# A change to a kernel

A Trainium2 kernel in raw Bass. Each change is traced through the code before it is run; then its result is given, and at the end why.

## The inputs

From the reference program:

~~~python
D_MODEL = 1024
BATCH = 1
SEQ = 512
DEPTH = 1
CONV_WIDTH = 512
CONV_KERNEL = 31
N_HEADS = 8
QK_NOPE_DIM = 64
QK_ROPE_DIM = 32
V_HEAD_DIM = 64
Q_LORA_RANK = 384
KV_LORA_RANK = 256
ROPE_THETA = 10000.0
Q_BLOCK = 128
QK_HEAD_DIM = QK_NOPE_DIM + QK_ROPE_DIM
MLA_WIDTH = N_HEADS * V_HEAD_DIM
D_FF = 2816
FFN_KERNEL = 3
N_BRANCHES = 2
NORM_EPS = 1e-6
IN_SPLITS = (2 * CONV_WIDTH, Q_LORA_RANK, KV_LORA_RANK, QK_ROPE_DIM, N_BRANCHES * D_MODEL)
D_IN = 2 * CONV_WIDTH + Q_LORA_RANK + KV_LORA_RANK + QK_ROPE_DIM + N_BRANCHES * D_MODEL
ATT_HEADS = 8
ATT_HEAD_DIM = 128
KV_LATENT = 256
IDX_HEADS = 8
IDX_DIM = 64
TOPK_MAX = 256
ATT_SCALE = ATT_HEAD_DIM ** -0.5
INDEX_SCALE = (IDX_HEADS ** -0.5) * (IDX_DIM ** -0.5)
DN_HEADS = 8
DN_DK = 128
DN_DV = 128
CONV_WIDTH_2 = 4
CHUNK = 64
N_GROUPS = 4
EXPERTS_PER_GROUP = 8
N_EXPERTS = N_GROUPS * EXPERTS_PER_GROUP
EXPERT_TOPK = 2
EXPERT_FF = 512
MOE_BLOCK = 128
LN_EPS = 1e-5
RMS_EPS = 1e-6
N_IN = sum(COL_SIZES)
def setup_inputs(seed=0):
    out = dict(first_inputs(seed))
    for name, value in second_inputs(seed + 1).items():
        if name != "x":
            out[name + "_2"] = value
    return out
def setup_inputs(seed=0):
    import zlib
    import numpy as np
    out = dict(_drawn_inputs(seed))
    spreads = {}
    factors = {'norm1_g': 4.662,
     'conv_dw_b': 3.056,
     'conv_ln_g': 4.217,
     'conv_ln_b': 4.872,
     'b_conv_out': 3.364,
     'q_norm_g': 8.0,
     'kv_norm_g': 8.0,
     'norm2_g': 3.224,
     'ffn_dw_b': 3.06,
     'b_ada_2': 3.941,
     'kv_norm_g_2': 8.0,
     'dn_norm_g_2': 26.552}
    for name, (base, spread) in spreads.items():
        noise = np.random.default_rng([zlib.crc32(name.encode()), seed]).standard_normal(out[name].shape)
        drawn = base * np.exp(spread * noise) if base else spread * noise
        out[name] = jnp.asarray(drawn.astype(out[name].dtype))
    for name, factor in factors.items():
        out[name] = (out[name] * factor).astype(out[name].dtype)
    return out
~~~

## The kernel

This version passes the check below. Parts that the changes do not touch are left out, as marked.

~~~python
from contextlib import ExitStack
import numpy as np
import concourse.bass as bass
from concourse import mybir
ACT = mybir.ActivationFunctionType
ALU = mybir.AluOpType
AX = mybir.AxisListType
F32 = mybir.dt.float32
I32 = mybir.dt.int32
U32 = mybir.dt.uint32
P = 128
S = 512
TT = S // P
D = 1024
DT = D // P
CW, CK = 512, 31
CT = CW // P
HPAD = CK // 2
H1, NOPE, ROPE, VD = 8, 64, 32, 64
QR, KVR = 384, 256
FF = 2816
FT = FF // P
RING = 4
CHUNK = 32
BANKS = 8
EPS = 1e-6
TWO_PI = 2.0 * np.pi
class Plan:
    def __init__(self):
        self.blocks = []
        self.jobs = []
        self.number = {}
        self.emptied = {}
        self.count = {"act": 0, "dve": 0}
        self.first = {}
        self.last_user = {}
    def weights(self, blocks):
        at = len(self.blocks)
        self.blocks += blocks
        return at
    def align(self, n):
        while len(self.blocks) % CHUNK + n > CHUNK:
            self.blocks.append(None)
# ... lines 44 to 58 left out
def column_blocks(weight, rows, cols):
    return [(weight, k, cols) for k in range(rows // P)]
def span(a, n=P):
    return ("cols", a, n)
def make_plan():
    p = Plan()
    plan_first(p)
    plan_second(p)
    while len(p.blocks) % CHUNK:
        p.blocks.append(None)
    return p
# ... lines 70 to 150 left out
def experts_array(inputs):
    gate, up = inputs["w_gate_2"][0], inputs["w_up_2"][0]
    half = EF // 2
    both = np.concatenate([gate[:, :, :half], up[:, :, :half], gate[:, :, half:], up[:, :, half:]], axis=2)
    out = np.zeros((NE, 3, P, CHUNK * P), np.float32)
    for i, (w, tiles) in enumerate(((both[:, :D // 2], 4), (both[:, D // 2:], 4), (inputs["w_down_2"][0], 4))):
        out[:, i] = w.reshape(NE, tiles, P, -1).transpose(0, 2, 1, 3).reshape(NE, P, -1)
    return out
def stream_array(inputs, plan):
    n = len(plan.blocks) // CHUNK
    out = np.zeros((n, P, CHUNK, P), np.float32)
    for i, b in enumerate(plan.blocks):
        if b is not None:
            out[i // CHUNK, :, i % CHUNK] = block_array(inputs, b)
    return out.reshape(n, P, CHUNK * P)
def columns(a, tiles):
    return a.reshape(tiles, P).T
VECS = {}
def vec_layout():
    at = 0
    for name, n in (("norm1_g", 8), ("conv_dw_w", CT * CK), ("conv_dw_b", CT), ("conv_ln_g", CT),
                    ("conv_ln_b", CT), ("b_conv_out", 8), ("q_norm_g", 3), ("kv_norm_g", 2),
                    ("norm2_g", 8), ("ffn_dw_w", 2 * FT * 3), ("ffn_dw_b", 2 * FT),
                    ("norm_f_g", 8), ("freq", 1), ("phase", 1), ("turn", 1),
                    ("b_ada_2", 48), ("kv_norm_g_2", 2), ("conv_w_2", 24 * 4),
                    ("dn_norm_g_2", 1), ("ln_g_2", 8), ("ln_b_2", 8)):
        VECS[name] = (at, n)
        at += n
    return at
NVEC = vec_layout()
def vec_array(inputs):
    out = np.zeros((P, NVEC), np.float32)
    def put(name, a):
        at, n = VECS[name]
        out[:, at:at + n] = a
    def flat(name):
        return inputs[name].reshape(inputs[name].shape[-1])
# ... lines 188 to 205 left out
class Core:
    def __init__(self, nc, ctx, plan, args):
# ... lines 208 to 210 left out
        self.ps = ctx.enter_context(nc.psum_tensor("banks", [P, BANKS, 512], F32))
# ... lines 212 to 216 left out
        self.arena = self.sb("arena", [P, ARENA])
# ... lines 218 to 221 left out
        rows = nc.dram_tensor("expert_rows", [NB * SLOTS, D], F32, kind="Internal").ap()
        results = nc.dram_tensor("expert_results", [NB * SLOTS, D], F32, kind="Internal").ap()
        self.x_spill = nc.dram_tensor("first_result", [P, TT, D], F32, kind="Internal").ap()
        self.mod_rows = nc.dram_tensor("modulation_rows", [6, D], F32, kind="Internal").ap()
        self.y_spill = nc.dram_tensor("attention_result", [P, DT, S], F32, kind="Internal").ap()
# ... lines 227 to 229 left out
    def sb(self, name, shape, dt=F32):
        return self.ctx.enter_context(self.nc.sbuf_tensor(name, shape, dt))
    def sem(self, name):
        if name not in self.sems:
            self.sems[name] = self.ctx.enter_context(self.nc.semaphore(name))
        return self.sems[name]
    def vec(self, name, i=0):
        at = VECS[name][0] + i
        return self.vecs[:, at:at + 1]
    def view(self, at, *shape):
        n = int(np.prod(shape))
        assert at + n <= ARENA, (at, n)
        v = self.arena[:, at:at + n]
        if len(shape) == 2:
            return v.rearrange("p (a b) -> p a b", a=shape[0])
        if len(shape) == 3:
            return v.rearrange("p (a b c) -> p a b c", a=shape[0], b=shape[1])
        return v
    def bank(self, name, i):
        return self.ps[:, self.plan.number[name, i] % BANKS, :]
    def reused(self, name, i):
        return self.plan.number[name, i] >= BANKS
    def bank_free(self, name, i):
        return self.put_away(*self.plan.jobs[self.plan.number[name, i] - BANKS][:2])
    def finished(self, name, i):
        return self.sem("job_done"), self.plan.number[name, i] + 1
    def put_away(self, name, i):
        who, value = self.plan.emptied[name, i]
        return self.sem("emptied_" + who), value
    def landed(self, at):
        n = at // CHUNK
        return self.sem(f"weights{n % RING}"), 16 * (n // RING + 1)
    def weight(self, at, n=1):
        o = at % CHUNK * P
        return self.ring[:, at // CHUNK % RING, o:o + n * P]
    def emptied(self, who, name, i):
        self.given[who] += 1
        assert self.plan.emptied[name, i] == (who, self.given[who]), (name, i, who)
        return self.sem("emptied_" + who)
ARENA = 34936 + 64
X_, H_, BIG_ = 0, 4096, 8192
U_ = BIG_ + FT * S
CV_ = U_ + CT * (S + CK - 1)
C_ = CV_ + CT * S
SQ_ = C_ + 3072
RS_ = SQ_ + 4 * S
TAB_ = RS_ + S
TMP_ = TAB_ + S
O_ = TMP_ + 6 * S
SM_ = O_ + 2048
def load_weights(c, sp):
    for n in range(len(c.plan.blocks) // CHUNK):
        if n >= RING:
            sp.wait_ge(c.sem("job_done"), c.plan.last_user[n - RING] + 1)
        sp.dma_start(c.ring[:, n % RING, :], c.args["stream"][n]).then_inc(c.sem(f"weights{n % RING}"), 16)
# ... lines 285 to 294 left out
    def gemm(name, i, rhs, tiles, ready=None):
        if c.reused(name, i):
            pe.wait_ge(*c.bank_free(name, i))
        bank, at = c.bank(name, i), c.plan.first[name, i]
        for k in range(tiles):
            if k == 0 or (at + k) % CHUNK == 0:
                pe.wait_ge(*c.landed(at + k))
            if ready:
                pe.wait_ge(c.sem(ready), k + 1)
            m = pe.matmul(bank, c.weight(at + k), rhs(k), start=k == 0, stop=k == tiles - 1)
        m.then_inc(c.sem("job_done"), 1)
    def column_sum(name, k, tiles):
        if k == 0 and c.reused(name, 0):
            pe.wait_ge(*c.bank_free(name, 0))
        squares[0] += 1
        pe.wait_ge(c.sem("squares"), squares[0])
        m = pe.matmul(c.bank(name, 0), c.ones[:, :], sq[:, k % 4, :], start=k == 0, stop=k == tiles - 1)
        m.then_inc(c.sem("job_done") if k == tiles - 1 else sq_used, 1)
    def column_sums(name, tiles):
        for k in range(tiles):
            column_sum(name, k, tiles)
# ... lines 316 to 418 left out
    def squares(source, tiles, before=lambda k: None, tables=False):
        for k in range(tiles):
            if tables and k == tiles - 1:
                a.activation(nmax[:, 3:4], eps, ACT.Sqrt)
            before(k)
            if k >= 4:
                used[0] += 1
                a.wait_ge(c.sem("squares_used"), used[0])
            a.activation(sq[:, k % 4, :], source(k), ACT.Square).then_inc(c.sem("squares"), 1)
        used[0] += tiles - 1 - max(tiles - 4, 0)
    def root(name, width, out=None):
        a.wait_ge(*c.finished(name, 0))
        bank = c.bank(name, 0)
        a.activation(rstd if out is None else out, bank, ACT.Sqrt, bias=eps, scale=1.0 / width) \
            .then_inc(c.emptied("act", name, 0), 1)
# ... lines 434 to 556 left out
    def rows_times_root(out, source, gain, tiles, name, root):
        for k in range(tiles):
            v.scalar_tensor_tensor(out[:, k, :], source[:, k, :], c.vec(gain, k), root, ALU.mult, ALU.mult) \
                .then_inc(c.sem(name), 1)
# ... lines 561 to 607 left out
    def rotate(bank, out, scale):
        v.scalar_tensor_tensor(out[64:96], bank[64:96], scale, tab[64:96], ALU.mult, ALU.mult)
        m = v.scalar_tensor_tensor(tmp[64:96, 5, :], bank[96:P], scale, tab[96:P], ALU.mult, ALU.mult)
        return m
# ... lines 612 to 726 left out
def first_pool(c, g):
    kT, kr = c.view(BIG_ + 4096, H1, S), c.view(C_ + 5 * S, S)
    g.wait_ge(c.sem("kr_turned"), 1)
    for h in range(H1):
        g.tensor_copy(kT[64:96, h, :], kr[64:96]).then_inc(c.sem("kr_spread"), 1)
HA, AD = 8, 128
CKV = 256
IH, ID = 8, 64
TOPK = 128
ATT_SCALE = AD ** -0.5
INDEX_SCALE = IH ** -0.5 * ID ** -0.5
DH = 8
NE, NG, EG, EF = 32, 4, 8, 512
SLOTS = 64
OVER = 16
NB = NE + OVER
ALPHA = 2.0 ** 0.25
LN_EPS = 1e-5
SET_ASIDE = -1e30
FUTURE = -1e38
TAKEN = -3e38
C_QA = 0
C_CK = C_QA + HA * AD
C_QI = C_CK + CKV
C_KI = C_QI + IH * ID
C_WI = C_KI + ID
C_DN = C_WI + IH
C_A = C_DN + 3 * D
C_B = C_A + DH
C_Z = C_B + DH
C_G = C_Z + D
DC_ORDER = tuple(range(8, 16)) + tuple(range(8)) + tuple(range(16, 24))
BLK = 32
def decays_at(i):
    return {10: (0, 2), 11: (4, 6), 12: (1, 3), 13: (5, 7)}.get(i, ())
def queries_at(i):
    return {13: (0, 2), 14: (4, 6), 16: (1, 3), 17: (5, 7)}.get(i, ())
def turns_x(i):
    return i % 4 == 2 and i < HA * TT
def place(b):
    return b // 2 + 4 * (b % 2)
# ... lines 768 to 814 left out
    def merge_32(pair):
        for b in pair:
            p.job("P0", b, "dve")
        for b in pair:
            p.job("vt", b, "dve")
    def merge_32_done(pair):
        for b in pair:
            p.job("Y0", b, "act")
            p.job("X0", b, "dve")
    def merge_64(pair):
        for b in pair:
            p.job("P1", b, "dve")
        for b in pair:
            p.job("Y1", b, "act")
# ... lines 829 to 873 left out
QI_, KI_, CK_, MADD_ = B0, B0 + 2048, B0 + 2560, B0 + 3584
QA_, KH_, VH_ = B0 + 5632, B0 + 9728, B0 + 13824
Y_, YT_, PB_ = B0 + 17920, B0 + 19968, B0 + 24064
RS2_ = PB_ + 2048
Q_, K_, V_, BA_ = B0, B0 + 4096, B0 + 8192, B0 + 12288
QE_, ST_, MSK_ = BA_ + 8192, BA_ + 9216, BA_ + 10240
M_, QK_, W_ = X_, BA_, BA_ + 4096
# ... lines 881 to 884 left out
TP_ = MSK_
MASK_32, MASK_64, TRI, TRI_STRICT = 5, 6, 7, 8
GATE1_, GS_, BS_ = QE_, ST_, MSK_
AG_, AB_ = H_ + 2 * D, H_ + 3 * D
LN_S, MV_S, ROOT_S, RSTD_S = 0, 48, 56, 60
# ... lines 890 to 892 left out
SQ_S, SK_S, RK_S, BK_S, BV_S, SO_S = WI_S, ARAW_S, TMP_S, TMP2_S, NALOG_S, DTB_S
SMALL = 576
def squares_view(c, i):
    return c.view((W_ + 1024, W_ + 1536, QE_, QE_ + 512)[i % 4], S)
def decay_view(c, b):
    return c.view(V_ + 512 * place(b), S)
def tokens(small, at):
    return small[:, at:at + 32].rearrange("p (t h) -> p t h", t=TT)
def sums(c, pe, name, tiles, source, counted, squares, used=True):
    pe.wait_ge(*c.bank_free(name[0], name[1]))
    bank = c.bank(name[0], name[1])
    for k in range(tiles):
        squares[0] += 1
        pe.wait_ge(c.sem(counted), squares[0])
        m = pe.matmul(bank, c.ones[:, :], source(k), start=k == 0, stop=k == tiles - 1)
        m.then_inc(c.sem("job_done") if k == tiles - 1 else c.sem("squares2_used"), 1)
# ... lines 909 to 917 left out
    def gemm(name, i, rhs, tiles, ready=None):
        if c.reused(name, i):
            pe.wait_ge(*c.bank_free(name, i))
        bank, at = c.bank(name, i), c.plan.first[name, i]
        for k in range(tiles):
            if k == 0 or (at + k) % CHUNK == 0:
                pe.wait_ge(*c.landed(at + k))
            if ready:
                pe.wait_ge(c.sem(ready), k + 1)
            m = pe.matmul(bank, c.weight(at + k), rhs(k), start=k == 0, stop=k == tiles - 1)
        m.then_inc(c.sem("job_done"), 1)
# ... lines 929 to 1018 left out
    def heads(b):
        return range(4 * (b % 2), 4 * (b % 2) + 4)
    def each(name, b, f):
        pe.wait_ge(*c.bank_free(name, b))
        bank = c.bank(name, b)
        for j, hd in enumerate(heads(b)):
            m = f(bank[:, j * P:(j + 1) * P], j, hd)
        m.then_inc(done, 1)
    def mm(out, lhsT, rhs, start=True, stop=True):
        return pe.matmul(out, lhsT, rhs, start=start, stop=stop)
    def ts(b):
        return slice(b // 2 * P, b // 2 * P + P)
    def pairs(at, b):
        return c.view(at + 512 * (b % 2), 4, P)
    def solved(at, b):
        return c.view(at + 512 * b, 4, P)
# ... lines 1035 to 1062 left out
    def merge_32(pair):
        for b in pair:
            pe.wait_ge(c.sem("unit"), 2 * TT)
            pe.wait_ge(c.sem("expanded"), b + 1)
            each("P0", b, lambda o, j, hd: mm(o, solved(M_, b)[:, j, :], pairs(Y0_, b)[:, j, :]))
        for b in pair:
            pe.wait_ge(c.sem("qkv_silu"), 16 + 4 * (b % 2) + 4)
            each("vt", b, lambda o, j, hd: pe.transpose(o, v_[:, hd, ts(b)], c.ident[:, :]))
    def merge_32_done(pair):
        for b in pair:
            pe.wait_ge(*c.put_away("P0", b))
            each("Y0", b, lambda o, j, hd: mm(o, pairs(X0_, b)[:, j, :], pairs(PP_, b)[:, j, :]))
            each("X0", b, lambda o, j, hd: mm(o, pairs(PP_, b)[:, j, :], pairs(X0_, b)[:, j, :]))
    def merge_64(pair):
        for b in pair:
            pe.wait_ge(*c.put_away("Y0", b))
            each("P1", b, lambda o, j, hd: mm(o, solved(M_, b)[:, j, :], pairs(Y1_, b)[:, j, :]))
        for b in pair:
            pe.wait_ge(*c.put_away("X0", b))
            pe.wait_ge(*c.put_away("P1", b))
            each("Y1", b, lambda o, j, hd: mm(o, pairs(X1_, b)[:, j, :], pairs(PP_, b)[:, j, :]))
# ... lines 1084 to 1107 left out
            def out(o, j, hd):
                mm(o, q[:, hd, ts(b)], st[:, hd, :], stop=False)
                return mm(o, solved(QK_, b)[:, j, :], v_[:, hd, ts(b)], start=False)
# ... lines 1111 to 1130 left out
    def out_gemm(i):
        t, f = i // 2, i % 2
        pe.wait_ge(*c.bank_free("wo2", i))
        bank, at = c.bank("wo2", i), c.plan.first["wo2", i]
        for k in range(DT):
            if DT * k % CHUNK == 0:
                pe.wait_ge(*c.landed(at + DT * k))
            m = pe.matmul(bank, mg[:, k, t * P:(t + 1) * P], c.weight(at + DT * k + 4 * f, 4),
                          start=k == 0, stop=k == DT - 1)
        m.then_inc(done, 1)
    def turn_h3(t):
        for f in range(2):
            pe.wait_ge(*c.bank_free("ht", 2 * t + f))
            bank = c.bank("ht", 2 * t + f)
            pe.wait_ge(c.sem("h3"), 2 * t + f + 1)
            for g_ in range(4):
                k = 4 * f + g_
                m = pe.transpose(bank[:, g_ * P:(g_ + 1) * P], htok[:, t, k * P:(k + 1) * P], c.ident[:, :])
            m.then_inc(done, 1)
    def router(t):
        pe.wait_ge(*c.bank_free("rt", t))
        bank, turned = c.bank("rt", t), h3_turned(c, t)
        pe.wait_ge(c.sem("route_weights"), 16)
        for k in range(DT):
            if k % 4 == 0:
                pe.wait_ge(*c.put_away("ht", 2 * t + k // 4))
            m = pe.matmul(bank[:, 0:36], turned[:, k, :], c.route_w[:, k, :], start=k == 0, stop=k == DT - 1)
        m.then_inc(done, 1)
# ... lines 1159 to 1178 left out
def h3_turned(c, t):
    return c.view(H_ + t % 2 * D, DT, P)
# ... lines 1181 to 1188 left out
    sem = c.sem
    def put(name, i, out, func=ACT.Copy, cols=512, **kw):
        a.wait_ge(*c.finished(name, i))
        bank = c.bank(name, i)
        a.activation(out, bank[:, 0:cols], func, **kw).then_inc(c.emptied("act", name, i), 1)
# ... lines 1194 to 1259 left out
    def pairs(at, b):
        return c.view(at + 512 * (b % 2), S)
    def decay_exps(b):
        upper, lower = c.view(QK_ + 512 * b, S), c.view(A5_ + 512 * (place(b) % 2), S)
        a.wait_ge(c.sem("decays"), place(b) + 1)
        put("gb", b, decay_view(c, b), ACT.Exp)
        a.activation(upper, upper, ACT.Exp)
        a.activation(lower, lower, ACT.Exp, scale=-1.0).then_inc(sem("decay_exps"), 1)
    def compact(b):
        m = c.view(M_ + 512 * b, 4, P)
        out = c.view(AC_, BLK, 32).rearrange("p s h -> p h s")
        a.wait_ge(c.sem("unit"), place(b) + 1)
        for r in range(0, P, BLK):
            last = a.activation(out[r:r + BLK, 4 * b:4 * b + 4, :], m[r:r + BLK, :, r:r + BLK], ACT.Copy)
        last.then_inc(sem("compacted"), 1)
    def expand(b):
        a.wait_ge(c.sem("inverse"), 1)
        if b >= 2:
            a.wait_ge(*c.finished("X0", b - 2))
        for at, of in ((Y0_, YC_), (X0_, XC_)):
            out = c.view(at + 512 * (b % 2), 4, P)
            blocks = c.view(of, BLK, 32).rearrange("p s h -> p h s")
            for r in range(0, P, BLK):
                last = a.activation(out[r:r + BLK, :, r:r + BLK], blocks[r:r + BLK, 4 * b:4 * b + 4, :], ACT.Copy)
        last.then_inc(sem("expanded"), 1)
# ... lines 1285 to 1323 left out
    def merge_32_done(pair):
        for b in pair:
            put("Y0", b, pairs(Y1_, b))
    def merge_64(pair):
        for b in pair:
            put("Y1", b, pairs(Y1_, b))
# ... lines 1330 to 1374 left out
    def root(t):
        a.wait_ge(c.sem("var_known"), t + 1)
        a.activation(sm[:, ROOT_S + t:ROOT_S + t + 1], sm[:, MV_S + 2 * t + 1:MV_S + 2 * t + 2], ACT.Sqrt,
                     bias=c.cons[:, 1:2]).then_inc(sem("rooted"), 1)
    def put_h3(i):
        put("ht", i, c.view(H_ + i // 2 % 2 * D + i % 2 * 512, 512))
# ... lines 1381 to 1400 left out
    sm, sem = c.small, c.sem
# ... lines 1402 to 1488 left out
    def per_head(table, b):
        g0 = 4 * (b % 2)
        return tokens(sm, table)[:, b // 2, g0:g0 + 4].unsqueeze(2).to_broadcast([P, 4, P])
    def per_token(table, b, j):
        at = table + 8 * (b // 2) + 4 * (b % 2) + j
        return sm[:, at:at + 1]
    def wide(bank):
        return bank.rearrange("p (j q) -> p j q", j=4)
    def pairs(at, b):
        return c.view(at + 512 * (b % 2), 4, P)
    def part(rows, b):
        g0 = 4 * (b % 2)
        return rows[:, g0:g0 + 4, b // 2 * P:b // 2 * P + P]
    def decays(b):
        v.wait_ge(*c.finished("gb", b))
        bank = c.bank("gb", b)
        upper, lower = c.view(QK_ + 512 * b, 4, P), pairs(A5_, place(b))
        v.tensor_tensor(upper, wide(bank), per_head(CUM_S, b), ALU.subtract)
        v.drain()
        v.tensor_scalar(lower, upper, 0.0, None, ALU.max)
        v.drain()
        v.tensor_scalar(upper, upper, 0.0, None, ALU.min).then_inc(sem("decays"), 1)
    def key_products(b):
        v.wait_ge(c.sem("decay_masked"), 2 * place(b) + 1)
        v.wait_ge(*c.finished("kk", b))
        bank = c.bank("kk", b)
        for j in range(4):
            m = v.scalar_tensor_tensor(c.view(M_ + 512 * b, 4, P)[:, j, :], bank[:, j * P:(j + 1) * P],
                                       per_token(BK_S, b, j), pairs(A5_, place(b))[:, j, :], ALU.mult, ALU.mult)
        m.then_inc(c.emptied("dve", "kk", b), 1)
    def query_products(b):
        v.wait_ge(c.sem("decay_masked"), 2 * place(b) + 2)
        v.wait_ge(*c.finished("qk", b))
        bank = c.bank("qk", b)
        upper = c.view(QK_ + 512 * b, 4, P)
        v.tensor_tensor(upper, wide(bank), upper, ALU.mult).then_inc(c.emptied("dve", "qk", b), 1)
        v.wait_ge(*c.put_away("gb", b))
        v.tensor_tensor(part(q, b), part(q, b), decay_view(c, b).rearrange("p (j q) -> p j q", j=4), ALU.mult) \
            .then_inc(sem("q_decayed"), 1)
# ... lines 1528 to 1594 left out
    def mask(i):
        return masks[:, i, :].unsqueeze(1).to_broadcast([P, 4, P])
    def merge_32(pair):
        for b in pair:
            v.wait_ge(*c.finished("P0", b))
            bank = c.bank("P0", b)
            v.tensor_tensor(pairs(PP_, b), wide(bank), mask(MASK_32), ALU.mult).then_inc(c.emptied("dve", "P0", b), 1)
        for b in pair:
            v.wait_ge(*c.finished("vt", b))
            bank = c.bank("vt", b)
            v.tensor_tensor(part(v_, b), wide(bank), per_head(BV_S, b), ALU.mult).then_inc(c.emptied("dve", "vt", b), 1)
    def merge_32_done(pair):
        for b in pair:
            v.wait_ge(*c.finished("X0", b))
            bank = c.bank("X0", b)
            v.tensor_copy(pairs(X1_, b), wide(bank)).then_inc(c.emptied("dve", "X0", b), 1)
    def merge_64(pair):
        for b in pair:
            v.wait_ge(*c.finished("P1", b))
            bank = c.bank("P1", b)
            v.tensor_tensor(pairs(PP_, b), wide(bank), mask(MASK_64), ALU.mult).then_inc(c.emptied("dve", "P1", b), 1)
# ... lines 1616 to 1710 left out
def residual(c, v, t):
    z = c.view(XTOK_, TT, D)[:, t, :]
    if t == 0:
        v.wait_ge(c.sem("residual_rows"), 32)
    v.scalar_tensor_tensor(z, z, c.small[:, MV_S + 2 * t:MV_S + 2 * t + 1], c.view(AG_, D), ALU.subtract, ALU.mult)
    v.drain()
    v.scalar_tensor_tensor(z, z, c.small[:, RSTD_S + t:RSTD_S + t + 1], c.view(AB_, D), ALU.mult, ALU.add) \
        .then_inc(c.sem("residual"), 1)
# ... lines 1719 to 1771 left out
    def unit(b):
        m = c.view(M_ + 512 * b, 4, P)
        g.wait_ge(*c.put_away("kk", b))
        g.affine_select(out=m, in_=m, compare_op=ALU.not_equal, fill=1.0, base=0, pattern=[[0, 4], [-1, P]],
                        channel_multiplier=1).then_inc(c.sem("unit"), 1)
# ... lines 1777 to 1791 left out
    for side in range(2):
# ... lines 1793 to 1801 left out
ADA_ = U_
MOD_TILES = 6 * D // P
# ... lines 1804 to 1835 left out
def modulation_act(c, a):
    row = c.view(ADA_, D)
    a.wait_ge(c.sem("condition_in"), 16)
    a.activation(row, row, ACT.Silu).then_inc(c.sem("condition"), 1)
def modulation_pool(c, g):
    g.dma_start(c.view(ADA_, D), c.args["c"].to_broadcast([P, D])).then_inc(c.sem("condition_in"), 16)
    for i in range(MOD_TILES):
        if i >= 4:
            g.wait_ge(c.sem("ada_used"), i - 3)
        g.dma_start(c.view(ADA_ + (2 + i % 4) * D, D), c.args["w_adaT"][i]).then_inc(c.sem(f"ada{i % 4}"), 16)
XTOK_, HTOK_ = BA_, Q_
RT_ = MSK_ + 9 * P
RT_LG, RT_EXP, RT_SEL = 0, 144, 164
RT_OH1, RT_OH2, RT_OHG, RT_ING, RT_O1, RT_O2, RT_T, RT_DESC, RT_THR, RT_BLK = \
    452, 580, 708, 724, 756, 788, 820, 1332, 1340, 1348
RT_NB, RT_END, RT_POS, RT_S, RT_BE, RT_HOME, RT_AWAY, RT_X = 1364, 1396, 1428, 1556, 1588, 1608, 1640, 1672
ROUTE = RT_X + OVER * NE
GATE_S, DEST_S, BLK_S = 484, 492, 500
LASTG_S = 264
SLOT_S, HERE_S, FAR_S = 64, 128, 256
FAR = 4096.0
APART = -1024.0
def route_dve(c, v):
    r = c.route
    def T(at, *shape):
        n = int(np.prod(shape))
        s = r[:, at:at + n]
        if len(shape) == 2:
            return s.rearrange("p (a b) -> p a b", a=shape[0])
        if len(shape) == 3:
            return s.rearrange("p (a b c) -> p a b c", a=shape[0], b=shape[1])
        return s
    def tt(out, a, b, op):
        v.tensor_tensor(out, a, b, op)
        v.drain()
    def red(out, a, op):
        v.tensor_reduce(out, a, AX.X, op)
        v.drain()
    def over(a, n):
        return a.unsqueeze(2).to_broadcast([P, TT, n])
    def first_max(out, values, n, top):
        desc = T(RT_DESC, 8)[:, 8 - n:8].unsqueeze(1).to_broadcast([P, TT, n])
        t, m = T(RT_T, TT, n), T(RT_S, TT)
        red(top, values, ALU.max)
        tt(t, values, over(top, n), ALU.is_equal)
        tt(t, t, desc, ALU.mult)
        red(m, t, ALU.max)
        tt(out, t, over(m, n), ALU.is_equal)
# ... lines 1884 to 1936 left out
    v.tensor_copy(c.small[:, FAR_S:FAR_S + 8].bitcast(I32), far).then_inc(c.sem("destinations"), 1)
    v.drain()
    v.wait_ge(c.sem("route_exps"), 1)
    gates = c.small[:, GATE_S:GATE_S + 8].rearrange("p (k t) -> p k t", k=2)
    zg, den = T(RT_S + 16, TT), T(RT_S + 20, TT)
    red(zg, T(RT_EXP, TT, NG), ALU.add)
    v.tensor_scalar(den, ex[:, 16:20], 1.0, None, ALU.add)
    v.drain()
    tt(den, den, zg, ALU.mult)
    v.reciprocal(gates[:, 0, :], den)
    v.drain()
    tt(gates[:, 1, :], gates[:, 0, :], ex[:, 16:20], ALU.mult)
    last = c.small[:, LASTG_S:LASTG_S + TT * LAST].rearrange("p (t e) -> p t e", t=TT)
    for k, at in enumerate((RT_OH1, RT_OH2)):
        tt(T(RT_X + 64 * k, TT, LAST), T(at, TT, NE)[:, :, NE - LAST:],
           gates[:, k, :].unsqueeze(2).to_broadcast([P, TT, LAST]), ALU.mult)
    tt(last, T(RT_X, TT, LAST), T(RT_X + 64, TT, LAST), ALU.add)
    be = T(RT_BE, OVER + 1)
    x = r[0:1, RT_X:RT_X + OVER * NE].rearrange("p (a b) -> p a b", a=OVER)
    tt(x, end[0:1].unsqueeze(1).to_broadcast([1, OVER, NE]),
       T(RT_BLK, OVER)[0:1].unsqueeze(2).to_broadcast([1, OVER, NE]), ALU.is_le)
    red(be[0:1, 0:OVER], x, ALU.add)
    v.tensor_scalar(be[0:1, 0:OVER], be[0:1, 0:OVER], float(NE - 1), None, ALU.min)
    v.tensor_copy(be[0:1, OVER:OVER + 1], end[0:1, NE - 1:NE])
    v.drain()
    v.tensor_copy(c.small[0:1, BLK_S:BLK_S + OVER + 1].bitcast(I32), be[0:1]).then_inc(c.sem("blocks"), 1)
    residual(c, v, TT - 1)
def pair_slots(c, p):
    here = c.small[:, HERE_S:HERE_S + TT * NE].rearrange("p (t e) -> p t e", t=TT)[:, :, 2 * p:2 * p + 2]
    slot = c.small[:, SLOT_S:SLOT_S + SLOTS].unsqueeze(1).unsqueeze(1)
    return (c.view(XS_, TT, 2, SLOTS), slot.to_broadcast([P, TT, 2, SLOTS]),
            here.unsqueeze(3).to_broadcast([P, TT, 2, SLOTS]))
def slots_of_pair(c, v, p):
    if p:
        v.wait_ge(c.sem("gathered"), 2 * p)
    v.tensor_tensor(*pair_slots(c, p), ALU.is_equal).then_inc(c.sem("slots"), 1)
def route_counts(c, g):
    r = c.route
    g.iota(r[:, RT_DESC:RT_DESC + 8], pattern=[[-1, 8]], base=8, channel_multiplier=0, allow_small_or_imprecise_dtypes=True)
    g.iota(r[:, RT_THR:RT_THR + 7], pattern=[[SLOTS, 7]], base=SLOTS, channel_multiplier=0,
           allow_small_or_imprecise_dtypes=True)
    g.iota(r[:, RT_HOME:RT_HOME + NE], pattern=[[SLOTS, NE]], base=0, channel_multiplier=0,
           allow_small_or_imprecise_dtypes=True)
    g.iota(r[:, RT_AWAY:RT_AWAY + NE], pattern=[[-SLOTS, NE]], base=SLOTS * (NE - 1), channel_multiplier=0,
           allow_small_or_imprecise_dtypes=True)
    g.iota(c.small[:, SLOT_S:SLOT_S + SLOTS], pattern=[[1, SLOTS]], base=int(APART), channel_multiplier=0,
           allow_small_or_imprecise_dtypes=True)
    g.memset(r[:, RT_SEL + 128:RT_SEL + 160], 0.0)
    g.iota(r[:, RT_BLK:RT_BLK + OVER], pattern=[[1, OVER]], base=0, channel_multiplier=0,
           allow_small_or_imprecise_dtypes=True)
    g.drain()
    g.memset(c.cons[:, 3:4], 0.0).then_inc(c.sem("counts"), 1)
def route_pool(c, g):
    g.wait_ge(c.sem("destinations"), 1)
    g.wait_ge(c.sem("zeroed"), 32)
    htok = c.view(HTOK_, TT, D)
    for k in range(2):
        for t in range(TT):
            i = FAR_S + 4 * k + t
            g.indirect_dma_start(
                out=c.xs_rows, out_offset=bass.IndirectOffsetOnAxis(ap=c.small[:, i:i + 1].bitcast(U32), axis=0),
                in_=htok[:, t, :], in_offset=None, bounds_check=NB * SLOTS - 1, oob_is_err=False) \
                .then_inc(c.sem("scattered"), 16)
HALF = EF // 2
XS_ = QE_
XST_ = XS_ + 512
HB_ = XST_ + 4 * 512
assert HB_ + 2 * HALF <= MSK_ + 8 * P
SG_ = RT_
HT_ = SG_ + 2 * HALF
YO_ = HT_ + 2 * HALF
GR_ = YO_ + 3 * 512
MID = NE // 2
LAST = 2
GT_, GSEL_ = Q_ + 2 * D, Q_ + 3 * D
OVER_TURNED, OVER_HIDDEN, OVER_OUT = 2, 1, MID % 3
TOGETHER = 4
GU_BANK, Y_BANK, T_BANK, H_BANK = 0, 2, 4, 6
assert GR_ + 512 <= ARENA
def expert_place(c, n, part):
    i = 3 * (n % 3) + part
    if i < RING:
        return c.ring[:, (len(c.plan.blocks) // CHUNK + i) % RING, :]
    return c.view((X_, BA_ + 4096, K_, V_, H_)[i - RING], CHUNK * P)
def expert_products(c, pe, n, b, xsT, landed, last, turned=None, half=None):
    out = c.ps[:, GU_BANK + b, :]
    for part in range(2):
        w = expert_place(c, n, part).rearrange("p (k h n) -> p k h n", k=4, h=2)
        if turned:
            pe.wait_ge(*turned(part))
        pe.wait_ge(*landed(part))
        for k in range(4):
            d = 4 * part + k
            row = xsT[:, d % 4, d // 4 * SLOTS:(d // 4 + 1) * SLOTS]
            for side in range(2):
                m = pe.matmul(out[side * SLOTS:(side + 1) * SLOTS], row, w[:, k, side, :], start=d == 0, stop=d == DT - 1)
        if part == 0 and half:
            m.then_inc(half, 1)
    m.then_inc(last, 1)
def expert_down(c, pe, n, b, hT, last):
    out = c.ps[:, Y_BANK + b, :]
    w = expert_place(c, n, 2).rearrange("p (f h n) -> p f h n", f=4, h=2)
    for f in range(4):
        row = hT[:, f % 2, f // 2 * SLOTS:(f // 2 + 1) * SLOTS]
        for side in range(2):
            m = pe.matmul(out[side * SLOTS:(side + 1) * SLOTS], row, w[:, f, side, :], start=f == 0, stop=f == 3)
    m.then_inc(last, 1)
def expert_turn(c, pe, source, bank, n, last):
    for k in range(n):
        m = pe.transpose(c.ps[:, bank, k * P:(k + 1) * P], source[:, k * P:(k + 1) * P], c.ident[:, :])
    m.then_inc(last, 1)
def over_rows(c):
    return c.view(XS_, 512)
def turned_view(c, b):
    return c.view(XST_ + b * 512, 4, P)
def hidden_view(c, b):
    return c.view(HB_ + b * HALF, HALF)
def hidden_turned_view(c, b):
    return c.view(HT_ + b * HALF, 2, P)
def over_count(c, engine):
    engine.wait_ge(c.sem("blocks"), 1)
    return engine.value_load(c.small[0:1, BLK_S + OVER:BLK_S + OVER + 1].bitcast(I32), min_val=0, max_val=OVER)
def over_blocks(engine, used, body):
    with engine.Fori(0, OVER // TOGETHER) as i:
        with engine.If(i * TOGETHER < used):
            for j in range(TOGETHER):
                body(i * TOGETHER + j)
def slot_rows(blocks, n):
    return blocks[n].rearrange("s (h n) -> h s n", h=2)
def experts_sp(c, sp):
    chunks = len(c.plan.blocks) // CHUNK
    def load(n, part):
        sp.dma_start(expert_place(c, n, part), c.args["experts"][n, part]).then_inc(c.sem(f"expert{part}_{n % 3}"), 16)
    sp.wait_ge(*c.finished("P1", 2 * TT - 1))
    load(1, 1)
    for i in range(2):
        sp.wait_ge(c.sem("job_done"), c.plan.last_user[chunks - 4 + i] + 1)
        load(0, i)
    sp.wait_ge(*c.finished("ba", DT - 1))
    load(2, 0)
    sp.wait_ge(*c.put_away("bd", DT - 1))
    load(1, 2)
    sp.wait_ge(*c.finished("wo2", 2 * TT - 1))
    load(0, 2)
    load(1, 0)
    load(2, 1)
    sp.wait_ge(*c.finished("rt", TT - 1))
    sp.wait_ge(c.sem("residual"), TT)
    load(2, 2)
    def body(i):
        e = sp.value_load(c.small[0:1, bass.ds(i + BLK_S, 1)].bitcast(I32), min_val=0, max_val=NE - 1)
        sp.wait_ge(c.sem("over_free"), i + 1)
        sp.wait_ge(c.sem("down_done"), MID)
        sp.wait_ge(c.sem("gathered"), MID + 2)
        sp.wait_ge(c.sem("slots"), MID // 2 + 2)
        sp.wait_ge(c.sem("scattered"), 16 * 2 * TT)
        for part in range(3):
            sp.dma_start(expert_place(c, MID - 1, part),
                         c.args["experts"][bass.ds(e, 1), part].rearrange("a p n -> (a p) n")) \
                .then_inc(c.sem("over_weights"), 16)
        for side in range(2):
            sp.dma_start(over_rows(c)[side * SLOTS:(side + 1) * SLOTS],
                         c.xs_blocks[bass.ds(i + NE, 1)].rearrange("a s (h n) -> h (a s) n", h=2)[side]) \
                .then_inc(c.sem("over_weights"), 16)
    for n in range(3, NE):
        if n == MID + 2:
            over_blocks(sp, over_count(c, sp), body)
            sp.wait_ge(c.sem("over_done"), 1)
        sp.wait_ge(c.sem("half_done"), n - 2)
        load(n, 0)
        sp.wait_ge(c.sem("gate_up_done"), n - 2)
        load(n, 1)
        sp.wait_ge(c.sem("down_done"), n - 2)
        load(n, 2)
def experts_pe(c, pe):
    def gather(p, side):
        slots, htok = c.view(XS_, TT, P), c.view(HTOK_, TT, D)
        pe.wait_ge(c.sem("slots"), p + 1)
        if p:
            pe.wait_ge(c.sem("rows_copied"), 4 * (p - 1) + 2 * side + 2)
        for k in range(4):
            d = 4 * side + k
            for t in range(TT):
                m = pe.matmul(c.ps[:, T_BANK + side, k * P:(k + 1) * P], htok[:, t, d * P:(d + 1) * P], slots[:, t, :],
                              start=t == 0, stop=t == TT - 1)
        m.then_inc(c.sem("gathered"), 1)
    def turn_last():
        pe.wait_ge(c.sem("slots"), NE // 2 + LAST)
        for e in range(LAST):
            slots = c.view(GSEL_ + 512 * e, TT, P)
            for t in range(TT):
                m = pe.transpose(c.ps[:, T_BANK + e, t * P:(t + 1) * P], slots[:, t, :], c.ident[:, :])
            m.then_inc(c.sem("turned"), 1)
    def add_sum(t):
        pe.wait_ge(c.sem("early_sums"), t + 1)
        for side in range(2):
            pe.matmul(c.ps[:, SUM_BANK[t] + side, :], c.ident[:, :], c.view(Z_ + t * D, 2, 512)[:, side, :],
                      start=True, stop=False)
    def add_last(t):
        for side in range(2):
            pe.wait_ge(c.sem("output_read"), NE - 1 + side)
            m = pe.matmul(c.ps[:, SUM_BANK[t] + side, :], c.view(GT_ + 512 * side, 512)[:, t * P:(t + 1) * P],
                          c.view(YO_ + 512 * side, 512), start=False, stop=True)
        m.then_inc(c.sem("down_done"), 1)
    def down(n):
        pe.wait_ge(c.sem(f"expert2_{n % 3}"), 16 * (n // 3 + 1))
        pe.wait_ge(c.sem("hidden_copied"), n + 1)
        if n >= 2:
            pe.wait_ge(c.sem("output_read"), n - 1)
        expert_down(c, pe, n, n % 2, hidden_turned_view(c, n % 2), c.sem("down_done"))
    def body(i):
        pe.wait_ge(c.sem("over_weights"), 80 * i + 80)
        pe.wait_ge(c.sem("rows_copied"), 2 * MID + 2)
        expert_turn(c, pe, over_rows(c), T_BANK, 4, c.sem("over_turned"))
        pe.wait_ge(c.sem("over_turned_copied"), i + 1)
        pe.wait_ge(c.sem("hidden"), MID + 1)
        expert_products(c, pe, MID - 1, 0, turned_view(c, OVER_TURNED), lambda part: (c.sem("over_weights"), 80 * i + 80),
                        c.sem("over_gate_up"))
        pe.wait_ge(c.sem("over_hidden"), i + 1)
        pe.wait_ge(c.sem("hidden_copied"), MID - 1)
        expert_turn(c, pe, hidden_view(c, OVER_HIDDEN), H_BANK, 2, c.sem("over_hidden_turned"))
        pe.wait_ge(c.sem("over_hidden_copied"), i + 1)
        pe.wait_ge(c.sem("output_read"), MID - 1)
        expert_down(c, pe, MID - 1, 0, hidden_turned_view(c, 0), c.sem("over_down"))
        pe.wait_ge(c.sem("over_output"), i + 1)
    for side in range(2):
        gather(0, side)
    pe.wait_ge(*c.put_away("rank", 0))
    used = over_count(c, pe)
    for n in range(NE):
        if n >= 2:
            pe.wait_ge(c.sem("hidden"), n - 1)
        expert_products(c, pe, n, n % 2, turned_view(c, n % 4),
                        lambda part: (c.sem(f"expert{part}_{n % 3}"), 16 * (n // 3 + 1)), c.sem("gate_up_done"),
                        lambda part: (c.sem("rows_copied"), 4 * (n // 2) + 2 * part + n % 2 + 1), c.sem("half_done"))
        if n:
            down(n - 1)
        if n == MID:
            over_blocks(pe, used, body)
        if n == NE - 1:
            turn_last()
        if n + 2 < NE:
            gather(n // 2 + 1, n % 2)
        pe.wait_ge(c.sem("hidden"), n + 1)
        if n >= 2:
            pe.wait_ge(c.sem("hidden_copied"), n - 1)
        expert_turn(c, pe, hidden_view(c, n % 2), H_BANK + n % 2, 2, c.sem("hidden_turned"))
    pe.wait_ge(c.sem("turned_copied"), LAST)
    add_sum(0)
    down(NE - 1)
    add_sum(1)
    add_last(0)
    add_last(1)
    for t in range(2, TT):
        add_sum(t)
        add_last(t)
def experts_act(c, a):
    def rows(p, side):
        a.wait_ge(c.sem("gathered"), 2 * p + side + 1)
        if p >= 2:
            a.wait_ge(c.sem("gate_up_done"), 2 * p - 2)
        bank = c.ps[:, T_BANK + side, :].rearrange("p (k e s) -> p k e s", k=4, e=2)
        for e in range(2):
            a.activation(turned_view(c, (2 * p + e) % 4)[:, :, side * SLOTS:(side + 1) * SLOTS], bank[:, :, e, :],
                         ACT.Copy).then_inc(c.sem("rows_copied"), 1)
    def body(i):
        a.wait_ge(c.sem("over_turned"), i + 1)
        a.activation(c.view(XST_ + OVER_TURNED * 512, 512), c.ps[:, T_BANK, :], ACT.Copy) \
            .then_inc(c.sem("over_turned_copied"), 1)
        a.wait_ge(c.sem("over_gate_up"), i + 1)
        a.wait_ge(c.sem("hidden"), MID + 1)
        a.activation(c.view(SG_, HALF), c.ps[:, GU_BANK, 0:HALF], ACT.Silu).then_inc(c.sem("over_silu"), 1)
    for side in range(2):
        rows(0, side)
    used = over_count(c, a)
    for n in range(NE):
        a.wait_ge(c.sem("gate_up_done"), n + 1)
        if n >= 2:
            a.wait_ge(c.sem("hidden"), n - 1)
        a.activation(c.view(SG_ + n % 2 * HALF, HALF), c.ps[:, GU_BANK + n % 2, 0:HALF], ACT.Silu) \
            .then_inc(c.sem("silu"), 1)
        if n == MID:
            over_blocks(a, used, body)
        if n + 2 < NE:
            rows(n // 2 + 1, n % 2)
    for e in range(LAST):
        a.wait_ge(c.sem("turned"), e + 1)
        a.activation(c.view(GT_ + 512 * e, 512), c.ps[:, T_BANK + e, :], ACT.Copy).then_inc(c.sem("turned_copied"), 1)
def experts_dve(c, v):
    def body(i):
        v.wait_ge(c.sem("over_silu"), i + 1)
        v.wait_ge(c.sem("hidden_turned"), MID)
        v.tensor_tensor(hidden_view(c, OVER_HIDDEN), c.view(SG_, HALF), c.ps[:, GU_BANK, HALF:EF], ALU.mult) \
            .then_inc(c.sem("over_hidden"), 1)
        v.wait_ge(c.sem("over_hidden_turned"), i + 1)
        v.wait_ge(c.sem("down_done"), MID - 1)
        v.tensor_copy(c.view(HT_, HALF), c.ps[:, H_BANK, 0:HALF]).then_inc(c.sem("over_hidden_copied"), 1)
        v.tensor_tensor(*pair_slots(c, MID // 2 + 1), ALU.is_equal)
        v.drain()
        v.wait_ge(c.sem("over_down"), i + 1)
        v.wait_ge(c.sem(f"stored_rows{OVER_OUT}"), 32 * len(range(OVER_OUT, MID, 3)))
        v.wait_ge(c.sem("output_free"), i + 1)
        v.tensor_tensor(c.view(YO_ + OVER_OUT * 512, 512), c.ps[:, Y_BANK, :], c.view(GR_, 512), ALU.mult) \
            .then_inc(c.sem("over_output"), 1)
    v.wait_ge(c.sem("gate_row"), 32)
    used = over_count(c, v)
    slots_of_pair(c, v, 1)
    for n in range(NE):
        if n and n % 2 == 0 and n + 2 < NE:
            slots_of_pair(c, v, n // 2 + 1)
        v.wait_ge(c.sem("silu"), n + 1)
        if n >= 2:
            v.wait_ge(c.sem("hidden_turned"), n - 1)
        v.tensor_tensor(hidden_view(c, n % 2), c.view(SG_ + n % 2 * HALF, HALF), c.ps[:, GU_BANK + n % 2, HALF:EF],
                        ALU.mult).then_inc(c.sem("hidden"), 1)
        if n == NE - 1:
            output_last(c, v, n - 1)
        elif n:
            output(c, v, n - 1)
        if n == MID:
            over_blocks(v, used, body)
        v.wait_ge(c.sem("hidden_turned"), n + 1)
        if n >= 2:
            v.wait_ge(c.sem("down_done"), n - 1)
        v.tensor_copy(c.view(HT_ + n % 2 * HALF, HALF), c.ps[:, H_BANK + n % 2, 0:HALF]) \
            .then_inc(c.sem("hidden_copied"), 1)
        if n == NE - LAST:
            last_slots(c, v)
    early_sum(c, v, 0)
    output_last(c, v, NE - 1)
    for t in range(1, TT):
        early_sum(c, v, t)
def last_slots(c, v):
    here = c.small[:, HERE_S:HERE_S + TT * NE].rearrange("p (t e) -> p t e", t=TT)
    gate = c.small[:, LASTG_S:LASTG_S + TT * LAST].rearrange("p (t e) -> p t e", t=TT)
    slot = c.small[:, SLOT_S:SLOT_S + SLOTS].unsqueeze(1).to_broadcast([P, TT, SLOTS])
    v.wait_ge(c.sem("gathered"), NE)
    for side in range(2):
        for e in range(LAST):
            n = NE - LAST + e
            out = c.view(GSEL_ + 512 * side, TT, 2, SLOTS)[:, :, 1 - side if e == 0 else side, :]
            v.tensor_tensor(out, slot, here[:, :, n:n + 1].to_broadcast([P, TT, SLOTS]), ALU.is_equal)
            v.drain()
            m = v.tensor_tensor(out, out, gate[:, :, e:e + 1].to_broadcast([P, TT, SLOTS]), ALU.mult)
        m.then_inc(c.sem("slots"), 1)
def output_last(c, v, n):
    v.wait_ge(c.sem("down_done"), n + 1)
    for side in range(2):
        if n == NE - LAST:
            v.wait_ge(c.sem(f"stored_rows{side}"), 32 * len(range(side, NE - LAST, 3)))
        r = slice(side * SLOTS, (side + 1) * SLOTS)
        m = slice((1 - side) * SLOTS, (2 - side) * SLOTS) if n == NE - LAST else r
        o = v.tensor_tensor(c.view(YO_ + 512 * side, 512)[m], c.ps[r, Y_BANK + n % 2, :], c.view(GR_, 512)[r], ALU.mult)
        if n == NE - 1 or side == 1:
            o.then_inc(c.sem("output_read"), 1)
def early_sum(c, v, t):
    gates = c.small[:, GATE_S:GATE_S + 8].rearrange("p (k t) -> p k t", k=2)
    z = c.view(Z_ + t * D, D)
    v.wait_ge(c.sem(f"gathered{t}"), 16)
    v.scalar_tensor_tensor(z, c.view(Y0_ROWS + t * D, D), gates[:, 0, t:t + 1], c.view(XTOK_, TT, D)[:, t, :],
                           ALU.mult, ALU.add)
    v.drain()
    v.wait_ge(c.sem(f"gathered{4 + t}"), 16)
    v.scalar_tensor_tensor(z, c.view(Y1_ROWS + t * D, D), gates[:, 1, t:t + 1], z, ALU.mult, ALU.add) \
        .then_inc(c.sem("early_sums"), 1)
def output(c, v, n):
    v.wait_ge(c.sem("down_done"), n + 1)
    if n >= 3:
        v.wait_ge(c.sem(f"stored_rows{n % 3}"), 32 * (n // 3))
    if n == MID:
        v.wait_ge(c.sem("over_done"), 1)
    v.tensor_tensor(c.view(YO_ + n % 3 * 512, 512), c.ps[:, Y_BANK + n % 2, :], c.view(GR_, 512), ALU.mult) \
        .then_inc(c.sem("output_read"), 1)
def experts_pool(c, g):
    def body(i):
        g.wait_ge(c.sem("over_output"), i + 1)
        g.sem_inc(c.sem("over_free"), 1)
        for side in range(2):
            g.dma_start(c.y_blocks[bass.ds(i + NE, 1)].rearrange("a s (h n) -> h (a s) n", h=2)[side],
                        c.view(YO_ + OVER_OUT * 512, 512)[side * SLOTS:(side + 1) * SLOTS]).then_inc(c.sem("over_stored"), 16)
        g.wait_ge(c.sem("over_stored"), 32 * i + 32)
        g.sem_inc(c.sem("output_free"), 1)
    for n in range(NE):
        if n == MID:
            g.sem_inc(c.sem("output_free"), 1)
            g.sem_inc(c.sem("over_free"), 1)
            over_blocks(g, over_count(c, g), body)
            g.sem_inc(c.sem("over_done"), 1)
        if n >= NE - LAST:
            break
        g.wait_ge(c.sem("output_read"), n + 1)
        for side in range(2):
            g.dma_start(slot_rows(c.y_blocks, n)[side],
                        c.view(YO_ + n % 3 * 512, 512)[side * SLOTS:(side + 1) * SLOTS]) \
                .then_inc(c.sem(f"stored_rows{n % 3}"), 16)
    for j in range(3):
        g.wait_ge(c.sem(f"stored_rows{j}"), 32 * len(range(j, NE - LAST, 3)))
LNG_, LNB_ = Q_, Q_ + D
Y0_ROWS, Y1_ROWS, Z_ = K_, H_, V_
FIN_S = 556
SUM_BANK = (T_BANK, GU_BANK, H_BANK, Y_BANK)
def sum_bank(c, t):
    return c.ps[:, SUM_BANK[t]:SUM_BANK[t] + 2, :].rearrange("p a b -> p (a b)")
def final_act(c, a):
    fin = c.small[:, FIN_S:FIN_S + 20]
    a.activation(fin[:, 8:9], c.cons[:, 1:2], ACT.Sqrt)
    for t in range(TT):
        z = c.view(Z_ + t * D, D)
        a.wait_ge(c.sem("early_sums"), t + 1)
        a.wait_ge(c.sem("down_done"), NE + t + 1)
        a.activation(z, sum_bank(c, t), ACT.Copy, accum_out=fin[:, 12 + t:13 + t])
        a.drain()
        a.activation(fin[:, t:t + 1], fin[:, 12 + t:13 + t], ACT.Copy, scale=-1.0 / D).then_inc(c.sem("mean_known"), 1)
        a.drain()
        a.activation(c.view(Y0_ROWS + t * D, D), z, ACT.Square, bias=fin[:, t:t + 1], accum_out=fin[:, 4 + t:5 + t])
        a.drain()
        a.activation(fin[:, 8 + t:9 + t], fin[:, 4 + t:5 + t], ACT.Sqrt, bias=c.cons[:, 1:2], scale=1.0 / D) \
            .then_inc(c.sem("last_root"), 1)
def final_dve(c, v):
    fin = c.small[:, FIN_S:FIN_S + 20]
    lng, lnb = c.view(LNG_, D), c.view(LNB_, D)
    v.wait_ge(c.sem("norm_rows"), 32)
    for t in range(TT):
        y1, z = c.view(Y1_ROWS + t * D, D), c.view(Z_ + t * D, D)
        v.wait_ge(c.sem("mean_known"), t + 1)
        v.scalar_tensor_tensor(y1, z, fin[:, t:t + 1], lng, ALU.add, ALU.mult)
        v.wait_ge(c.sem("last_root"), t + 1)
        v.reciprocal(fin[:, 16 + t:17 + t], fin[:, 8 + t:9 + t])
        v.drain()
        v.scalar_tensor_tensor(z, y1, fin[:, 16 + t:17 + t], lnb, ALU.mult, ALU.add).then_inc(c.sem("finished"), 1)
def final_pool(c, g):
    for t in range(TT):
        for k, at in enumerate((Y0_ROWS, Y1_ROWS)):
            i = DEST_S + 4 * k + t
            g.indirect_dma_start(
                out=c.view(at + t * D, D), out_offset=None, in_=c.y_rows,
                in_offset=bass.IndirectOffsetOnAxis(ap=c.small[:, i:i + 1].bitcast(U32), axis=0)) \
                .then_inc(c.sem(f"gathered{4 * k + t}"), 16)
def final_sp(c, sp):
    sp.wait_ge(c.sem("gathered"), NE)
    for at, name in ((LNG_, "ln_g_row"), (LNB_, "ln_b_row")):
        sp.dma_start(c.view(at, D), c.args[name].to_broadcast([P, D])).then_inc(c.sem("norm_rows"), 16)
    for t in range(TT):
        sp.wait_ge(c.sem("finished"), t + 1)
        sp.dma_start(c.args["out"][t * P:(t + 1) * P, :], c.view(Z_ + t * D, D)).then_inc(c.sem("stored"), 16)
    sp.wait_ge(c.sem("stored"), 16 * TT)
def constants_pool(c, g):
    g.memset(c.cons[:, 0:1], EPS)
    g.memset(c.view(U_, CT * (S + CK - 1)), 0.0).then_inc(c.sem("pads"), 1)
    g.memset(c.ones[:, :], 1.0).then_inc(c.sem("constants"), 1)
    g.drain()
    g.affine_select(out=c.ident[:, :], in_=c.ones[:, :], compare_op=ALU.is_equal, fill=0.0, base=0,
                    pattern=[[-1, P]], channel_multiplier=1).then_inc(c.sem("constants"), 1)
def program(nc, plan, args):
# ... lines 2391 to 2394 left out
        def _(pe):
            first_pe(c, pe)
            second_pe(c, pe)
            experts_pe(c, pe)
        @block.scalar
        def _(act):
            first_act(c, act)
            second_act(c, act)
            experts_act(c, act)
            final_act(c, act)
        @block.vector
        def _(dve):
            first_dve(c, dve)
            dve.drain()
            second_dve(c, dve)
            route_dve(c, dve)
            experts_dve(c, dve)
            final_dve(c, dve)
        @block.gpsimd
        def _(pool):
            constants_pool(c, pool)
            first_pool(c, pool)
            pool.wait_ge(*c.put_away("mo", DT - 1))
            modulation_pool(c, pool)
            second_pool(c, pool)
            route_pool(c, pool)
            experts_pool(c, pool)
            final_pool(c, pool)
# ... lines 2423 to 2437 left out
def kernel(**inputs):
# ... lines 2439 to 2443 left out
    arrays = {
# ... lines 2445 to 2450 left out
        "a_log": np.tile(inputs["a_log_2"], (1, TT)),
        "dt_bias": np.tile(inputs["dt_bias_2"], (1, TT)),
# ... lines 2453 to 2460 left out
    args = {k: nc.dram_tensor("in_" + k, a.shape, mybir.dt.from_np(a.dtype), kind="ExternalInput").ap()
            for k, a in arrays.items()}
    args["out"] = nc.dram_tensor("out_0", (S, D), F32, kind="ExternalOutput").ap()
# ... lines 2464 to 2467 left out
~~~

## The check

Each version is built for the chip and then run in the instruction-level simulator with its race detector on. The run must end, and the outputs must be finite and agree with the reference within bounds. A version can fail by a data race, a semaphore race, a deadlock, NaN or inf, wrong values, a read of memory that it has not written, or a refusal by the build. The simulator fills memory that was never written with NaN and refuses most reads of bytes that still belong to an earlier tile.

## Change 1, to the kernel above

~~~diff
--- before.py
+++ after.py
@@ -2134,7 +2134,7 @@
                       start=True, stop=False)
     def add_last(t):
         for side in range(2):
-            pe.wait_ge(c.sem("output_read"), NE - 1 + side)
+            pe.wait_ge(c.sem("output_read"), NE + side)
             m = pe.matmul(c.ps[:, SUM_BANK[t] + side, :], c.view(GT_ + 512 * side, 512)[:, t * P:(t + 1) * P],
                           c.view(YO_ + 512 * side, 512), start=False, stop=True)
         m.then_inc(c.sem("down_done"), 1)
@@ -2182,12 +2182,8 @@
             pe.wait_ge(c.sem("hidden_copied"), n - 1)
         expert_turn(c, pe, hidden_view(c, n % 2), H_BANK + n % 2, 2, c.sem("hidden_turned"))
     pe.wait_ge(c.sem("turned_copied"), LAST)
-    add_sum(0)
     down(NE - 1)
-    add_sum(1)
-    add_last(0)
-    add_last(1)
-    for t in range(2, TT):
+    for t in range(TT):
         add_sum(t)
         add_last(t)
 def experts_act(c, a):
~~~

### Trace

1. The diff, hunk by hunk.
- `add_last`: the wait on `output_read` goes from `NE - 1 + side` (31, 32) to `NE + side` (32, 33). It guards the matmul that reads `GT_` and `YO_ + 512 * side` and accumulates into `SUM_BANK[t] + side`.
- Tail of `experts_pe`: `add_sum(0)` moves behind `down(NE - 1)`, and `add_sum(1)` moves behind `add_last(0)`. The order becomes `down(31)`, then sum and last for t = 0..3. Banks 4/5, 0/1, 6/7, 2/3; semaphores `early_sums`, `output_read`, `down_done`.

2. Can `output_read` reach 33? In `experts_dve`, trips n = 1..30 call `output(c, v, n - 1)` for 0..29, giving 30. Trip 31 calls `output_last` with 30; `if n == NE - 1 or side == 1` lets only side 1 increment: 31. `output_last(c, v, NE - 1)` increments on both sides: 32, then 33. `body` increments `over_output` instead. The total is 33, so the new waits can be met.

3. Are 32 and 33 the right values? `YO_` half 0 takes expert 30 in partitions 64..127 (`m` swapped) and expert 31 in 0..63; half 1 the reverse. Half 0 is complete at 32 and half 1 at 33. The old 31 and 32 were each one short, which needs explaining in a passing kernel: there `add_sum(1)` came first and waited for `early_sums` 2. On VectorE that increment comes from `early_sum(1)`, issued after `output_last(31)`, and the Trainium skill states that VectorE's queue is strict FIFO. The move removes that cover, and the raised values restore it directly.

4. Does the new order make a cycle? VectorE runs `early_sum(0)`, `output_last(31)`, `early_sum(1)`, and so on. `early_sum(0)` needs `gathered0` and `gathered4`, which Pool issues after `stored_rows` for experts 0..29; none needs `down(31)`. TensorE's `down(31)` needs `hidden_copied` 32 and `output_read` 30, both issued before `early_sum(0)`. It raises `down_done` to 32, and `output_last(31)` waits for `n + 1` = 32. Then `add_sum(0)` needs `early_sums` 1 and `add_last(0)` needs 32 and 33: all earlier VectorE work. `add_sum(1)` needs `early_sums` 2, which, behind `output_last(31)` on VectorE, needs only DMA arrivals. No cycle.

5. What ordering did `add_sum(0)` give `down(31)` by standing in front? It implied `early_sums` 1. Without it, `down(31)` writes bank `Y_BANK + 1` = 3, last read by `output(29)`, covered by `output_read` 30. It reads `hidden_turned_view(c, 1)`, covered by `hidden_copied` 32, and weights at place 3*(31%3)+2 = 5, which is `BA_ + 4096`. `early_sum(0)` writes `Z_` = `V_` and reads `XTOK_` = `BA_`..`BA_ + 4095`, so no bytes meet.

6. Banks. t = 0, banks 4 and 5: `turned_copied` 2 shows ScalarE has read both. t = 1, banks 0 and 1: `hidden` 32, waited in the last loop trip, follows the gate reads through `silu`. t = 2, banks 6 and 7: read by the copies counted to `hidden_copied` 32. t = 3, banks 2 and 3: read by `output_last(30)` and `output_last(31)`, finished at 33. Could `start=True` clear another open group's bits? Each side has a whole bank, and a `first_mm` clears only its bank; fewer groups now stay open together.

7. ScalarE's `final_act` at t waits for `early_sums` t+1 and `down_done` 33 + t. Increments still come in the order `down(31)`, `add_last(0..3)`, so 33 + t means both sides of t are done. MATMULs complete in program order, so `add_sum(t)` has read `Z_ + t * D` before ScalarE overwrites it.

8. New concurrency: ScalarE may now finish t = 0 while VectorE runs `early_sum(1)`. ScalarE writes `Z_`, `Y0_ROWS` row 0 and `fin`; VectorE uses row 1 of `Z_`, `Y0_ROWS`, `Y1_ROWS`, `XTOK_`, and `GATE_S` columns 484..491, clear of `fin` at 556. ScalarE reads banks 4 and 5 while TensorE writes 0 and 1, which are different banks. `GT_` at `Q_ + 2 * D` onward lies clear of the rows `final_sp` loads at `Q_` and `Q_ + D`.

9. Weighing. The riskiest access is `add_last(0)` reading `YO_` without `early_sums` 2 in front of it; `pe.wait_ge(c.sem("output_read"), NE + side)` closes it with attainable values. Sums keep their operands and per-bank order. No fault found; a pass is expected.

Verdict before the run: it passes the check (chance of passing: 96 in 100).

### Result

The version passed the check. It also gave the right result on a Trainium2 chip.

## Why change 1 passed

A near version failed with a data race:

~~~text
RaceCondition: Single-core race (core 0)
READ(arena) without proper synchronization with prior op WRITE(arena) which is DVE instruction #1446, but this READ is only synchronized with DVE instructions through #1445.
Prior Instruction I-11253 : DVE TensorTensor wait:S[down_done]>=32 out=[dt.float32@arena_set+32896:[[35000, 64], [1, 512]]] in=[dt.float32@banks_set+1536:[[4096, 64], [1, 512]], dt.float32@arena_set+34432:[[35000, 64], [1, 512]]] op=AluOpType.mult  update:S[output_read]++1
[cut]
~~~

From that version to this one:

~~~diff
--- before.py
+++ after.py
@@ -2135,5 +2135,5 @@
     def add_last(t):
         for side in range(2):
-            pe.wait_ge(c.sem("output_read"), NE - 1 + side)
+            pe.wait_ge(c.sem("output_read"), NE + side)
             m = pe.matmul(c.ps[:, SUM_BANK[t] + side, :], c.view(GT_ + 512 * side, 512)[:, t * P:(t + 1) * P],
                           c.view(YO_ + 512 * side, 512), start=False, stop=True)
~~~

The riskiest access is the first accumulation read of `YO_` in `add_last(0)`. By the code, `output_read` counts 30 from `output` (experts 0 to 29), 31 from `output_last` for expert 30, then 32 and 33 from the two sides of expert 31. Half 0 of `YO_` is therefore complete only at 32 and half 1 at 33, which is exactly `NE + side`.

The near version kept `NE - 1 + side`. Its side-0 wait for 31 could pass before expert 31's side-0 write. The message names that write: `wait:S[down_done]>=32`, output at `arena_set+32896`, which is `YO_` since `GR_` at 34432 lies 3*512 further, from bank 3 at `banks_set+1536`. The read, which the message does not identify further, is likely the side-0 matmul in `add_last(0)`. Being synchronized only through #1445 fits the remaining `early_sums` 1 from `early_sum(0)`, issued just before.

In the earlier passing kernel the same short waits stood behind `add_sum(1)`. Its wait for `early_sums` 2 covered them, because `early_sum(1)`, which contains `v.drain()`, follows `output_last(c, v, NE - 1)` on VectorE. The deciding rule comes from the code's counts: the wait must include the increment of the last writer, unless another wait in front of the read covers that write, as `early_sums` 2 did.

The trace in hindsight. The forecast was right. Step 3 decided it: it saw that 31 and 32 were each one short, that `add_sum(1)` had hidden this, and that 32 and 33 replace the lost cover. Step 2's recount to 33 and step 4's order of VectorE and TensorE show that the new waits are met. The near version's message confirms step 3 on the side-0 half; the shortfall on side 1 follows from the same count but was not the pair reported. The pass settles the doubts in steps 5 to 8 for the simulator's checks, and the chip's right result is reported separately. No step rested on left-out lines.

To carry over. When a reorder moves a wait from in front of a read, recount the semaphore values of the waits that remain: a value one short can have been covered only by the moved wait, as `NE - 1 + side` was by `add_sum(1)`.
